# A change to a kernel

A Trainium2 kernel in Tile. Each change is traced through the code before it is run; then its result is given, and at the end why.

## The inputs

From the reference program:

~~~python
D_MODEL = 1024
BATCH = 1
SEQ = 256
DEPTH = 2
D_MIX = D_MODEL
S5_WIDTH = D_MIX // 4
S5_GROUP = 16
S5_NGROUPS = S5_WIDTH // S5_GROUP
S5_STATE = 64
SSD_WIDTH = (3 * D_MIX) // 8
SSD_HEADDIM = 64
SSD_HEADS = SSD_WIDTH // SSD_HEADDIM
SSD_NGROUPS = 2
SSD_STATE = 128
SSD_CHUNK = 128
GDN_WIDTH = D_MIX - S5_WIDTH - SSD_WIDTH
GDN_HEADDIM = 64
GDN_HEADS = GDN_WIDTH // GDN_HEADDIM
GDN_CHUNK = 64
CONV_K = 4
D_FF = 3584
N_EXPERTS = 8
TOP_K = 2
N_DENSE = (DEPTH + 1) // 2
N_MOE = DEPTH // 2
EPS = 1e-6
SSD_CONV_DIM = SSD_WIDTH + 2 * SSD_NGROUPS * SSD_STATE
GDN_CONV_DIM = 3 * GDN_WIDTH
IN_SIZES = (S5_WIDTH, SSD_WIDTH, SSD_CONV_DIM, SSD_HEADS, GDN_CONV_DIM, GDN_WIDTH, GDN_HEADS, GDN_HEADS)
D_IN_PROJ = sum(IN_SIZES)
IN_SPLITS = tuple(sum(IN_SIZES[:i + 1]) for i in range(len(IN_SIZES) - 1))
kernel_name = "hymba_s5_ssd_gdn_moe_trunk"
_first_inputs = setup_inputs
_narrow_inputs = setup_inputs
~~~

The reference program's inputs, by name, type and shape:

~~~text
x: float32 [1, 256, 1024]
norm_mix: float32 [2, 1024]
w_in: float32 [2, 1024, 3090]
w_out: float32 [2, 1024, 1024]
s5_a_re: float32 [2, 16, 64]
s5_a_im: float32 [2, 16, 64]
s5_b_re: float32 [2, 16, 64, 16]
s5_b_im: float32 [2, 16, 64, 16]
s5_c_re: float32 [2, 16, 16, 64]
s5_c_im: float32 [2, 16, 16, 64]
s5_d: float32 [2, 16, 16]
s5_log_step: float32 [2, 16]
s5_w_glu: float32 [2, 256, 256]
s5_norm: float32 [2, 256]
ssd_conv_w: float32 [2, 4, 896]
ssd_conv_b: float32 [2, 896]
ssd_dt_bias: float32 [2, 6]
ssd_a_log: float32 [2, 6]
ssd_d: float32 [2, 6]
ssd_norm: float32 [2, 384]
gdn_conv_w: float32 [2, 4, 1152]
gdn_a_log: float32 [2, 6]
gdn_dt_bias: float32 [2, 6]
gdn_norm: float32 [2, 64]
norm_ffn: float32 [2, 1024]
ff_w_gate: float32 [1, 1024, 3584]
ff_w_up: float32 [1, 1024, 3584]
ff_w_down: float32 [1, 3584, 1024]
moe_router: float32 [1, 1024, 8]
moe_w_gate: float32 [1, 8, 1024, 3584]
moe_w_up: float32 [1, 8, 1024, 3584]
moe_w_down: float32 [1, 8, 3584, 1024]
norm_final: float32 [1024]
~~~

## The kernel

This version passes the check below. Parts that the changes do not touch are left out, as marked.

~~~python
import math
from contextlib import ExitStack, contextmanager
import concourse.bass as bass
import concourse.tile as tile
from concourse import mybir
from concourse._compat import with_exitstack
F32 = mybir.dt.float32
F32R = mybir.dt.float32r
BF = mybir.dt.bfloat16
I32 = mybir.dt.int32
U8 = mybir.dt.uint8
AF = mybir.ActivationFunctionType
OP = mybir.AluOpType
AX = mybir.AxisListType
EPS = 1e-6
D = 1024
S = 256
DFF = 3584
NE = 8
C_U, C_ZS, C_XS, C_B, C_C, C_DT, C_QKV, C_ZG, C_BA = 0, 256, 640, 1024, 1280, 1536, 1542, 2694, 3078
NIN = 3090
RAWN = 2048
# ... lines 23 to 26 left out
S5E = 'GGV'
PRIO = {'s5p0': -400, 'sp0': 50, 'rec0': -150, 'ssdp0': -150, 'inv0': 400, 'zb0': 150, 'qkv0': -50, 'lq0': -400, 'ssd0': 50, 'pair0': -2500, 'pss0': 1000, 'wout0': 150, 's5c0': -400, 'gate0': 150, 'hT0': 150, 'sp1': -1000, 's5c1': 400, 'wout1': -50, 's5p1': 150, 'pss1': 2500, 'tok1': 400, 'z1': 1, 'lq1': -1000, 'rec1': 1000, 'zb1': 2500, 'hT1': -150, 'inv1': 1, 'qkv1': 1, 'gate1': -1000, 'ssdp1': -50, 'ssd1': -150}
# ... lines 29 to 34 stand in the diff
def tile_hymba_trunk(ctx: ExitStack, tc: tile.TileContext, p: dict, out: bass.AP):
    nc = tc.nc
    const = ctx.enter_context(tc.tile_pool(name="const", bufs=1))
    raws_pool = tc.tile_pool(name="raws", bufs=3)
    raws = raws_pool.__enter__()
    psum = ctx.enter_context(tc.tile_pool(name="psum", bufs=1, space=bass.MemoryType.PSUM))
    cur = {}
    class act:
        @staticmethod
        def tile(shape, dt, **kw):
            return cur['p'].tile(shape, dt, **kw)
    @contextmanager
    def scope(name, side="left"):
        old = cur.get('p')
        with tc.tile_pool(name=name, bufs=1, side=side) as pool:
# ... lines 50 to 59 left out
    def stage_pool(name, words, bufs, side="left"):
        with tc.tile_pool(name=name, bufs=bufs, side=side) as pool:
# ... lines 62 to 67 left out
    V, A, G, T = nc.vector, nc.scalar, nc.gpsimd, nc.tensor
    def ps(tag, name, shape=(128, 512), dt=F32):
        return psum.tile(list(shape), dt, tag=tag, name=name, bufs={"P": 2, "S": 2, "G": 4}[tag])
    col_i = act.tile([128, 128], I32, name="col_i")
    G.iota(col_i, pattern=[[1, 128]], base=0, channel_multiplier=0)
    row_i = act.tile([128, 128], I32, name="row_i")
    G.iota(row_i, pattern=[[0, 128]], base=0, channel_multiplier=1)
    ident = const.tile([128, 128], F32, name="ident")
    V.tensor_tensor(out=ident, in0=col_i, in1=row_i, op=OP.is_equal)
# ... lines 77 to 80 left out
    V.tensor_tensor(out=up_inc, in0=col_i, in1=row_i, op=OP.is_ge)
    lo_str = const.tile([128, 128], F32, name="lo_str")
    V.tensor_tensor(out=lo_str, in0=col_i, in1=row_i, op=OP.is_lt)
    neg_bf = const.tile([128, 128], BF, name="neg_bf")
    V.tensor_scalar(out=neg_bf, in0=lo_str, scalar1=-1e30, scalar2=None, op0=OP.mult)
    iota_f = const.tile([128, 128], F32, name="iota_f")
    V.tensor_scalar(out=iota_f, in0=col_i, scalar1=1, scalar2=None, op0=OP.add)
# ... lines 88 to 94 left out
    V.tensor_tensor(out=xr_i, in0=col_i, in1=row_i, op=OP.bitwise_xor)
    up_str = act.tile([128, 128], I32, name="up_str")
    V.tensor_tensor(out=up_str, in0=col_i, in1=row_i, op=OP.is_gt)
# ... lines 98 to 102 left out
        V.tensor_scalar(out=t_i, in0=xr_i, scalar1=lv, scalar2=None, op0=OP.logical_shift_right)
        V.tensor_scalar(out=t_i, in0=t_i, scalar1=1, scalar2=None, op0=OP.is_equal)
        V.tensor_tensor(out=m, in0=t_i, in1=up_str, op=OP.mult)
        lmask[b] = m
    X = const.tile([128, 2, D], F32, name="X")
# ... lines 108 to 140 left out
        pt = ps("S", "ptpar")
# ... lines 142 to 145 left out
        V.tensor_scalar(out=half2, in0=par2[:, :72], scalar1=0.5, scalar2=None, op0=OP.mult)
        columns(rows1, par1[:, 32:114], 82)
        V.tensor_scalar(out=half1[:, 32:112], in0=par1[:, 32:112], scalar1=0.5, scalar2=None, op0=OP.mult)
        V.tensor_scalar(out=half1[:, 112:114], in0=par1[:, 112:114], scalar1=4.0, scalar2=None, op0=OP.mult)
        V.tensor_tensor(out=wr, in0=wr, in1=bc(par1[:, 24:32], NE), op=OP.mult)
    columns(rows0, par1[:, 0:32], 32)
    cur['ring'], cur['pos'] = [lambda: raws.tile([128, RAWN], F32, name="raw", tag="raw")] * 3, 0
# ... lines 153 to 157 left out
    def load(src, k, n, more=None, parts=1):
        slot = cur['ring'][cur['pos'] % len(cur['ring'])]
        cur['pos'] += 1
        r = slot() if callable(slot) else slot
        v = r[:, :k * n].rearrange("p (k n) -> p k n", k=k)
        if more is None:
            src = src.rearrange("(k p) n -> p k n", p=128)
            for o in pieces(k, n, parts):
                nc.sync.dma_start(v[o], src[o])
        else:
            m = more.shape[1]
            nc.sync.dma_start(v[:, :, :n - m], src.rearrange("(k p) n -> p k n", p=128))
            nc.sync.dma_start(v[:, :, n - m:], more.rearrange("(k p) n -> p k n", p=128))
        return v
    def stage(src, on=V):
        k, n = src.shape[1], src.shape[2]
        pool, words = cur['stg']
        if isinstance(pool, list):
            his, los = pool
            h, l = (q[cur['sn'] % len(q)][:, :k * n].rearrange("p (k n) -> p k n", k=k) for q in (his, los))
            cur['sn'] += 1
        else:
            h, l = (pool.tile([128, words], F32R, name=t, tag=t)[:, :k * n].rearrange("p (k n) -> p k n", k=k)
                    for t in ("whi", "wlo"))
        A.activation(out=h, in_=src, func=AF.Copy)
        on.tensor_tensor(out=l, in0=src, in1=h.bitcast(F32), op=OP.subtract)
        return h, l
    def mm3(o, lhs, rhs, start, stop):
        (lh, ll), (rh, rl) = lhs, rhs
        T.matmul(o, lhsT=lh, rhs=rh, start=start, stop=False)
        T.matmul(o, lhsT=lh, rhs=rl, start=False, stop=False)
        T.matmul(o, lhsT=ll, rhs=rh, start=False, stop=stop)
    def rsqrt(a, shape, name, pool=None):
        y = (pool or act).tile(shape, F32, name=name + "_y", tag=f"rsy{shape[1]}", bufs=2)
        t = act.tile(shape, F32, name=name + "_t", tag=f"rst{shape[1]}", bufs=2)
        V.tensor_scalar(out=y.bitcast(I32), in0=a.bitcast(I32), scalar1=-0.5, scalar2=float(0x5f3759df),
                        op0=OP.mult, op1=OP.add)
        for _ in range(3):
# ... lines 196 to 201 left out
        V.tensor_scalar(out=t, in0=x, scalar1=1.0 / math.log(2.0), scalar2=MG, op0=OP.mult, op1=OP.add)
        V.tensor_scalar(out=t, in0=t, scalar1=-MG, scalar2=-126.0, op0=OP.add, op1=OP.max)
        V.tensor_scalar(out=t, in0=t, scalar1=127.0, scalar2=None, op0=OP.min)
        c1 = 0.693359375
        V.scalar_tensor_tensor(out=q, in0=t, scalar=-c1, in1=x, op0=OP.mult, op1=OP.add)
        V.scalar_tensor_tensor(out=q, in0=t, scalar=c1 - math.log(2.0), in1=q, op0=OP.mult, op1=OP.add)
        V.tensor_scalar(out=q, in0=q, scalar1=-0.36, scalar2=0.36, op0=OP.max, op1=OP.min)
        V.tensor_scalar(out=o, in0=q, scalar1=1.0 / 40320, scalar2=None, op0=OP.mult)
        for c in (5040, 720, 120, 24, 6, 2, 1):
            V.scalar_tensor_tensor(out=o, in0=o, scalar=1.0 / c, in1=q, op0=OP.add, op1=OP.mult)
        V.tensor_scalar(out=t.bitcast(I32), in0=t, scalar1=127.0, scalar2=2.0 ** 23, op0=OP.add, op1=OP.mult)
        V.scalar_tensor_tensor(out=o, in0=o, scalar=1.0, in1=t, op0=OP.add, op1=OP.mult)
# ... lines 214 to 219 left out
        V.tensor_tensor(out=a, in0=ss[:, 0:1], in1=ss[:, 1:2], op=OP.add)
        V.tensor_scalar(out=a, in0=a, scalar1=1.0 / D, scalar2=EPS, op0=OP.mult, op1=OP.add)
# ... lines 222 to 229 left out
        V.tensor_tensor(out=a, in0=ss[:, :, 0], in1=ss[:, :, 1], op=OP.add)
        V.tensor_scalar(out=a, in0=a, scalar1=1.0 / D, scalar2=EPS, op0=OP.mult, op1=OP.add)
        return a, rsqrt(a, [128, 2], "xr", pool)
    def along(r, pool):
        pb = ps("G", "prb")
# ... lines 235 to 237 left out
        A.activation(out=rB, in_=pb[:, 0:S], func=AF.Copy)
        return rB
    def rows_T(wcol, pool, scaled=False):
# ... lines 241 to 250 left out
                pt = ps("G", "pthT")
# ... lines 252 to 282 left out
        exact_exp(step, lstep, cpool.tile([128, 32], F32, name="xt"), cpool.tile([128, 32], F32, name="xq"))
# ... lines 284 to 286 left out
        tmp, tmp2, mag, ang, sn, cs, den = (t16(n) for n in ("tmp", "tmp2", "mag", "ang", "sn", "cs", "den"))
        V.tensor_tensor(out=ang, in0=aim, in1=stp, op=OP.mult)
        MG = 12582912.0
        V.tensor_scalar(out=tmp, in0=ang, scalar1=1.0 / (2 * math.pi), scalar2=MG, op0=OP.mult, op1=OP.add)
        V.tensor_scalar(out=tmp, in0=tmp, scalar1=-MG, scalar2=None, op0=OP.add)
        c1 = 6.28125
        c2 = 0.0019350051879882812
# ... lines 294 to 297 left out
        V.tensor_scalar(out=ang, in0=ang, scalar1=PI_, scalar2=-PI_, op0=OP.min, op1=OP.max)
        V.scalar_tensor_tensor(out=tmp2, in0=ang, scalar=-1.0, in1=ang, op0=OP.mult, op1=OP.max)
        V.tensor_scalar(out=tmp2, in0=tmp2, scalar1=-1.0, scalar2=math.pi / 2, op0=OP.mult, op1=OP.add)
        A.activation(out=sn, in_=ang, func=AF.Sin)
        A.activation(out=cs, in_=tmp2, func=AF.Sin)
        ex = t16("ex")
        V.tensor_tensor(out=ex, in0=are, in1=stp, op=OP.mult)
        exact_exp(mag, ex, t16("ext"), t16("exq"))
        V.tensor_tensor(out=s5m4, in0=mag, in1=mag, op=OP.mult)
        V.tensor_tensor(out=s5m4, in0=s5m4, in1=s5m4, op=OP.mult)
        V.memset(s5pre[:, 0, :], 1.0)
        V.memset(s5pim[:, 0, :], 0.0)
        V.tensor_tensor(out=s5pre[:, 1, :], in0=mag, in1=cs, op=OP.mult)
        V.tensor_tensor(out=s5pim[:, 1, :], in0=mag, in1=sn, op=OP.mult)
        V.tensor_tensor(out=den, in0=are, in1=are, op=OP.mult)
        V.tensor_tensor(out=tmp, in0=aim, in1=aim, op=OP.mult)
        V.tensor_tensor(out=den, in0=den, in1=tmp, op=OP.add)
# ... lines 315 to 502 left out
    def layer_mix(l, pm):
# ... lines 504 to 622 left out
        with scope("late", "right"):
# ... lines 624 to 667 left out
            def half(t, b, side):
                return t.rearrange("p h (q s b) -> p h q s b", s=2, b=b)[:, :, :, side, :]
# ... lines 670 to 673 left out
            def put(u, b, src):
                m = lmask[b].rearrange("p (q s b) -> p q s b", s=2, b=b)[:, :, 1, :]
                V.copy_predicated(half(DT[u], b, 1), m.unsqueeze(1).to_broadcast([128, 3, 64 // b, b]), src)
# ... lines 677 to 939 left out
            with scope("ssd"):
# ... lines 941 to 1010 left out
                for n in range(2):
# ... lines 1012 to 1016 left out
                    for j in range(3):
                        wc = par1[:, 102 + 3 * l + j:103 + 3 * l + j]
                        src = pt[:, j * 128:j * 128 + 128]
# ... lines 1020 to 1051 left out
        for n in range(2):
            for f in range(2):
                xs = X[:, n, f * 512:f * 512 + 512]
                V.tensor_tensor(out=xs, in0=xs, in1=accs[n][f], op=OP.add)
        mark(None, l)
    def ffn_dense(hT, pt, beside):
        wg, wu, wd = p['ff_w_gate'][0], p['ff_w_up'][0], p['ff_w_down'][0]
        accs = [[ps("PS"[n], f"acc{n}{f}") for f in range(2)] for n in range(2)]
        for m in range(7):
            gh = act.tile([128, 4, S], F32R, name="gh", bufs=2)
            glo = act.tile([128, 4, S], F32R, name="glo", bufs=2)
            for hf in range(2):
                pg, pu = ps("G", "pfg"), ps("G", "pfu")
                pgu = [(pp, load(w[:, m * 512 + hf * 256:m * 512 + hf * 256 + 256], 8, 256)) for pp, w in ((pg, wg), (pu, wu))]
# ... lines 1066 to 1074 left out
                if m + hf == 0:
                    with tc.high_priority(offset=FF[5]):
                        with using(pt):
                            _, r = rows_rstd()
                            rB = along(r, act)
                sg = act.tile([128, 512], F32, name="sg", tag="sg", bufs=2)
# ... lines 1081 to 1090 left out
            w3 = []
            for c2 in range(2):
                w3.append(stage(load(wd[m * 512 + c2 * 256:m * 512 + c2 * 256 + 256, :], 2, 1024)))
                if m < 6:
                    order = [(c2 * 2 + cc, n, f) for cc in range(2) for n in range(2) for f in range(2)]
                elif FF[1]:
                    order = [(c, n, f) for n in range(2) for f in range(2) for c in range(4)] if c2 else ()
                else:
                    order = [(c, n, f) for n in range(2) for c in range(4) for f in range(2)] if c2 else ()
                for c, n, f in order:
                    mm3(accs[n][f], (gh[:, c, n * 128:n * 128 + 128], glo[:, c, n * 128:n * 128 + 128]),
                        tuple(w[:, c % 2, f * 512:f * 512 + 512] for w in w3[c // 2]),
                        m == 0 and c == 0, m == 6 and c == 3)
        for n in range(2):
# ... lines 1105 to 1116 stand in the diff
        for n in range(2):
            xT = act.tile([128, 2, 4, 128], F32, name="xT", bufs=2)
            for k4 in range(2):
                pt = ps("G", "ptxT")
                for kk in range(4):
                    k = k4 * 4 + kk
                    T.transpose(pt[:, kk * 128:kk * 128 + 128], X[:, n, k * 128:k * 128 + 128], ident)
                o = xT[:, k4].rearrange("p k s -> p (k s)")
                if k4:
                    la = A.activation(out=o, in_=pt, func=AF.Copy)
# ... lines 1127 to 1129 left out
                T.matmul(plg[:, n * 8:n * 8 + 8], lhsT=xT[:, k // 4, k % 4, :], rhs=wr[:, k, :], start=(k == 0), stop=(k == 7))
# ... lines 1131 to 1137 stand in the diff
        sel = act.tile([128, 2, 8], F32, name="sel")
# ... lines 1139 to 1160 left out
        def rest():
# ... lines 1162 to 1167 left out
            V.tensor_reduce(out=cnt[:, 8:9], in_=over, axis=AX.X, op=OP.max)
            V.tensor_copy(r, rr)
            for n in range(2):
                V.tensor_scalar(out=cw[:, n, :], in0=lg[:, n, :], scalar1=t8[:, n, 0:1], scalar2=r[:, n:n + 1], op0=OP.subtract, op1=OP.mult)
            A.activation(out=cw, in_=cw, func=AF.Exp)
            A.activation(out=act.tile([128, 2], F32, name="pre"), in_=cw[:, :, 0], func=AF.Silu)
            V.tensor_tensor(out=cw, in0=cw, in1=sel_bf, op=OP.mult)
            den = act.tile([128, 2], F32, name="den")
            V.tensor_reduce(out=den, in_=cw, axis=AX.X, op=OP.add)
            V.reciprocal(out=den, in_=den)
# ... lines 1178 to 1195 stand in the diff
            v = slot[:, :2048].rearrange("p (k n) -> p k n", k=4)
            for q, w in enumerate((wg, wu)):
# ... lines 1198 to 1226 stand in the diff
        def one_hot(dst, n, e, first, on=G):
            io = iota_f[:, :n].unsqueeze(1).to_broadcast([128, dst.shape[2] // n, n])
# ... lines 1229 to 1313 stand in the diff
                    for q in range(2):
                        T.matmul(pp[64 * q:64 * q + 64], lhsT=x[:, k, :], rhs=w[:, 2 * q + kk, :], start=k == 0, stop=k == 7,
                                 tile_position=(0, 64 * q), skip_group_check=True)
            def few_up(pp, x, w, k2):
                for j in range(4):
                    T.matmul(pp[32 * j:32 * j + 32], lhsT=x[:, 2 * k2 + j % 2, :], rhs=w[:, j, :], start=k2 == 0, stop=k2 == 3,
                             tile_position=(0, 32 * j), skip_group_check=True)
            def gate(pgu, rs):
                sg = act.tile([128, 512], F32, name="sg", tag="sg", bufs=2)
# ... lines 1323 to 1335 stand in the diff
                h = act.tile([128, 4, n], F32, name="hs", tag=tag)
# ... lines 1337 to 1359 stand in the diff
                    for f in range(2):
                        T.matmul(acc[64 * f:64 * f + 64], lhsT=h[:, c, :], rhs=w[:, cc, f * 512:f * 512 + 512],
                                 start=m == 0 and c == 0, stop=m == 6 and c == 3, tile_position=(0, 64 * f), skip_group_check=True)
            def few_down(acc, h, w, c2, m):
                for j in range(4):
                    f, cc = j // 2, j % 2
                    T.matmul(acc[32 * j:32 * j + 32], lhsT=h[:, c2 * 2 + cc, :], rhs=w[:, cc, f * 512:f * 512 + 512],
                             start=m + c2 == 0, stop=m == 6 and c2 == 1, tile_position=(0, 32 * j), skip_group_check=True)
            def put(e, pz, n, f):
                xs = X[:, n, f * 512:f * 512 + 512]
                V.scalar_tensor_tensor(out=xs, in0=pz, scalar=cw[:, n, e:e + 1], in1=xs, op0=OP.mult, op1=OP.add)
            def split(acc, by=None):
                y = act.tile([128, 2, 512], F32R, name="y", tag="y", bufs=3)
                if by is None:
                    A.activation(out=y[:, 0], in_=acc, func=AF.Copy)
                    V.tensor_tensor(out=y[:, 1], in0=acc, in1=y[:, 0].bitcast(F32), op=OP.subtract)
                else:
                    A.activation(out=y[:, 0], in_=acc, func=AF.Identity, scale=by)
                    V.scalar_tensor_tensor(out=y[:, 1], in0=acc, scalar=by, in1=y[:, 0].bitcast(F32), op0=OP.mult, op1=OP.subtract)
                return y
            def final(src, wF):
                ss = act.tile([128, 2, 2], F32, name="ssf")
                for n in range(2):
                    for f in range(2):
                        j = act.tile([128, 512], F32, name="sqj", tag="sg", bufs=2)
                        A.activation(out=j, in_=src(n, f), func=AF.Square, accum_out=ss[:, n, f:f + 1])
                a = ss[:, :, 0]
                V.tensor_tensor(out=a, in0=a, in1=ss[:, :, 1], op=OP.add)
                V.tensor_scalar(out=a, in0=a, scalar1=1.0 / D, scalar2=EPS, op0=OP.mult, op1=OP.add)
                q = rsqrt(a, [128, 2], "xr")
                for n in range(2):
                    o = act.tile([128, D], F32, name="of", tag="y", bufs=3)
                    for f in range(2):
                        V.scalar_tensor_tensor(out=o[:, f * 512:f * 512 + 512], in0=src(n, f), scalar=q[:, n:n + 1],
                                               in1=wF[:, f * 512:f * 512 + 512], op0=OP.mult, op1=OP.mult)
                    (nc.sync, A)[n].dma_start(out[0, n * 128:n * 128 + 128, :], o)
            pzs = {}
            def norm_weight():
# ... lines 1398 to 1503 stand in the diff
                        pzs[n, f] = ps("G", "psc")
                        T.matmul(pzs[n, f], lhsT=ident, rhs=X[:, n, f * 512:f * 512 + 512], start=True, stop=False)
                down(*prev)
# ... lines 1507 to 1548 stand in the diff
    for l in range(2):
        with scope(f"mix{l}") as pm:
            layer_mix(l, pm)
        if l == 0:
            keep = scope("s5w1", "right")
            cur[1] = [None, keep]
            kp = keep.__enter__()
            with stage_pool("stgf", 2048, 2, "right"), scope("ffn") as pm, scope("ffnT", "right") as pt:
# ... lines 1557 to 1559 left out
                with scope("s5p", "right") as p5:
# ... lines 1561 to 1567 left out
        else:
# ... lines 1569 to 1582 stand in the diff
        'ff_w_gate', 'ff_w_up', 'ff_w_down', 'moe_router', 'moe_w_gate', 'moe_w_up', 'moe_w_down', 'norm_final']
_OUTS = [((1, 256, 1024), 'float32')]
def kernel(**inputs):
# ... lines 1586 to 1596 left out
    shape, dtype = _OUTS[0]
# ... lines 1598 to 1602 left out
~~~

## The check

Each version is built for the chip and then run in the instruction-level simulator with its race detector on. The run must end, and the outputs must be finite and agree with the reference within bounds. A version can fail by a data race, a semaphore race, a deadlock, NaN or inf, wrong values, a read of memory that it has not written, or a refusal by the build. The simulator fills memory that was never written with NaN and refuses most reads of bytes that still belong to an earlier tile. Tile gives a tile its slot at its first write; tiles of one tag take their slots in the order in which the code first writes them, while other ready work may be reordered; a deadlock over slots is found when the kernel is built.

## Change 1, to the kernel above

~~~diff
--- before.py
+++ after.py
@@ -29,6 +29,7 @@
 MO = 1
 FF = [1, 1, 1, 1, 2500, 0]
 AT = [0, 2, 5]
+RIGHT = 10
 def bc(ap, n):
     return ap.unsqueeze(2).to_broadcast([ap.shape[0], ap.shape[1], n])
 @with_exitstack
@@ -1105,12 +1106,12 @@
             for f in range(2):
                 xs = X[:, n, f * 512:f * 512 + 512]
                 V.scalar_tensor_tensor(out=xs, in0=accs[n][f], scalar=r[:, n:n + 1], in1=xs, op0=OP.mult, op1=OP.add)
-    def route(split_rows, cw, rk, cnt, r):
+    def route(cw, rk, cnt, r):
         caps = act.tile([1, 8], F32, name="caps")
         G.memset(caps, 64.0)
         for e in range(NE):
-            if SLOTS[e] != 64:
-                G.memset(caps[:, e:e + 1], SLOTS[e] + float(FEW) * (e == MANY))
+            if len(GROUPS[e]) > 1:
+                G.memset(caps[:, e:e + 1], float(sum(n for _, n in GROUPS[e])))
         on_bf = act.tile([128, 128], BF, name="on_bf")
         G.memset(on_bf, 1.0)
         plg = ps("P", "plg")
@@ -1131,7 +1132,6 @@
         with ExitStack() as st:
             if MO:
                 st.enter_context(tc.issue_after(la.ins)), st.enter_context(tc.issue_after(lv.ins))
-            split_rows()
             _, rr = rows_rstd()
         lg = plg[:, 0:16].rearrange("p (n e) -> p n e", n=2)
         t8 = act.tile([128, 2, 8], F32, name="t8")
@@ -1178,18 +1178,25 @@
             V.tensor_tensor(out=den, in0=den, in1=r, op=OP.mult)
             V.tensor_tensor(out=cw, in0=cw, in1=bc(den, 8), op=OP.mult)
         return rest
-    SLOTS = {0: 128, 1: 128, 2: 64, 3: 64, 4: 64, 5: 64, 6: 64, 7: 128}
-    MANY, FEW = 7, 32
+    FEW = 32
+    GROUPS = {e: [(0, 64)] for e in (2, 3, 4, 5, 6)}
+    GROUPS.update({e: [(0, 64), (64, FEW)] for e in (0, 1)})
+    GROUPS[7] = [(0, 64), (64, 64), (128, FEW)]
     BESIDE = [(e, m) for e in (3, 4, 5) for m in range(7)]
-    STEPS = [(e, m) for e in (2, 0) for m in range(7)]
-    STEPS += [x for m in range(7) for x in [(7, m)] + BESIDE[3 * m:3 * m + 3]]
-    STEPS += [(e, m) for e in (1, 6) for m in range(7)]
-    GATHER = {(2, 1): (((0, 0),), 1), (0, 1): (((7, 0), (7, 128)), 1), (7, 0): (((3, 0),), 3), (3, 1): (((4, 0),), 1),
-              (4, 1): (((5, 0),), 1), (5, 4): (((1, 0),), 1), (1, 1): (((6, 0),), 1)}
-    PLACE = {(2, 0): (0, 64), (0, 0): (0, 128), (7, 0): (256, 128), (7, 128): (128, FEW), (3, 0): (64, 64), (4, 0): (0, 64),
-             (5, 0): (64, 64), (1, 0): (0, 128), (6, 0): (0, 64)}
-    def moe():
+    STEPS = [(2, 0), (2, 1), (2, 2), (0, 0), (0, 1), (2, 3), (0, 2), (0, 3), (2, 4), (0, 4), (2, 5), (0, 5), (2, 6), (0, 6)]
+    STEPS += [x for m in range(7) for x in BESIDE[3 * m:3 * m + 1] + [(7, m)] + BESIDE[3 * m + 1:3 * m + 3]]
+    STEPS += [(1, 0), (6, 0), (1, 1), (6, 1), (1, 2), (1, 3), (6, 2), (1, 4), (6, 3), (1, 5), (6, 4), (1, 6), (6, 5), (6, 6)]
+    BATCHES = [[(2, 0)], [(0, 0), (0, 64), (7, 0), (7, 64), (7, 128)], [(3, 0), (4, 0), (5, 0), (6, 0), (1, 0), (1, 64)]]
+    PLACE, BOUNDS = {}, []
+    for batch_ in BATCHES:
+        c_ = sum(PLACE[k_][1] for k_ in PLACE)
+        for e_, f_ in batch_:
+            PLACE[e_, f_] = (sum(v_[1] for v_ in PLACE.values()), dict(GROUPS[e_])[f_])
+        BOUNDS.append((c_, sum(v_[1] for v_ in PLACE.values())))
+    NCOL = BOUNDS[-1][1]
+    def moe(ring):
         wg, wu, wd = p['moe_w_gate'][0], p['moe_w_up'][0], p['moe_w_down'][0]
+        cur['ring'], cur['pos'] = ring, 0
         def load_up(e, m, k2):
             slot = cur['ring'][cur['pos'] % len(cur['ring'])]
             cur['pos'] += 1
@@ -1198,29 +1205,40 @@
                 nc.sync.dma_start(v[:, 2 * q:2 * q + 2], w[e][256 * k2:256 * k2 + 256, m * 512:m * 512 + 512]
                                   .rearrange("(k p) n -> p k n", p=128))
             return v
-        def w_ups(e):
-            return [lambda m=m, k2=k2: load_up(e, m, k2) for m in range(7) for k2 in range(4)]
-        def w_downs(e):
-            return [lambda o=o: load(wd[e][o:o + 256, :], 2, 1024, parts=parts(e, o // 256)) for o in range(0, DFF, 256)]
-        def parts(e, i):
-            return 2 if e == STEPS[-1][0] and i > 11 else 1
-        def w_loads(e):
-            up, down = w_ups(e), w_downs(e)
-            return up[:4] + [f for m in range(1, 7) for f in up[4 * m:4 * m + 4] + down[2 * m - 2:2 * m]] + down[12:]
+        def load_down(e, i):
+            slot = cur['ring'][cur['pos'] % len(cur['ring'])]
+            cur['pos'] += 1
+            v = slot[:, :2048].rearrange("p (k n) -> p k n", k=2)
+            src = wd[e][256 * i:256 * i + 256, :].rearrange("(p k) n -> p k n", k=2)
+            if e == STEPS[-1][0] and i > 11:
+                for k in range(2):
+                    nc.sync.dma_start(v[:, k], src[:, k])
+            else:
+                nc.sync.dma_start(v, src)
+            return v
+        def ups(e, m):
+            return [lambda k2=k2: load_up(e, m, k2) for k2 in range(4)]
+        def downs(e, m):
+            return [lambda i=i: load_down(e, i) for i in (2 * m, 2 * m + 1)]
+        def w_loads(steps):
+            out, prev = [], None
+            for x in steps:
+                out += ups(*x) + (downs(*prev) if prev else [])
+                prev = x
+            return out + downs(*prev)
+        def of_block(g, c):
+            return g[:, 256 * (c // 2) + c % 2:256 * (c // 2) + 256:2]
         wcol = par1[:, 24:32]
-        hn_h = act.tile([128, 2, D], F32R, name="hn_h")
-        hn_l = act.tile([128, 2, D], F32R, name="hn_l")
         cw = act.tile([128, 2, 8], F32, name="cw")
         rk = act.tile([128, 2, 8], F32, name="rkk")
         cnt = act.tile([1, 10], I32, name="cnt")
         r = act.tile([128, 2], F32, name="r")
-        oh = act.tile([128, 2, 256], F32R, name="oh")
+        oh = act.tile([128, 2, NCOL], F32, name="oh")
         RS = {k: i for i, k in enumerate(PLACE)}
         rsl = act.tile([128, len(RS) + 1], F32, name="rsl")
         G.memset(rsl, 1.0)
         cws = rsl[:, len(RS):]
-        xe = act.tile([128, 8, 512], F32R, name="xe")
-        xs = act.tile([128, 8, 128 + FEW], F32, name="xs")
+        xs = act.tile([128, 8, NCOL], F32, name="xs")
         sums = act.tile([128, 2, FEW], F32, name="sums")
         for q in range(2):
             G.tensor_tensor(out=sums[:, q], in0=ident[:, 64 * q:64 * q + 32], in1=ident[:, 64 * q + 32:64 * q + 64], op=OP.add)
@@ -1229,85 +1247,70 @@
             for i in range(2):
                 on.tensor_scalar(out=dst[:, i].rearrange("p (r n) -> p r n", n=n), in0=io, scalar1=rk[:, i, e:e + 1],
                                 scalar2=-float(first), op0=OP.subtract, op1=OP.is_equal)
-        def gather(px, k, oh):
-            for q, src in enumerate((hn_h, hn_l)):
-                for n in range(2):
-                    T.matmul(px, lhsT=src[:, n, k * 128:k * 128 + 128], rhs=oh[:, n, :], start=q + n == 0, stop=q + n == 2)
-        def weigh(hi, lo, px, k):
-            A.activation(out=hi, in_=px, func=AF.Identity, scale=wcol[:, k:k + 1])
-            V.scalar_tensor_tensor(out=lo, in0=px, scalar=wcol[:, k:k + 1], in1=hi.bitcast(F32), op0=OP.mult,
-                                   op1=OP.subtract)
+        def gather(px, k, oh, src):
+            for n in range(2):
+                T.matmul(px, lhsT=src[:, n, k * 128:k * 128 + 128], rhs=oh[:, n, :], start=n == 0, stop=n == 1)
         def turned(oh, **kw):
             ot = act.tile([128, 2, 128], F32R, name="ohT", **kw)
             pt = ps("G", "ptoh", (128, 256))
             for n in range(2):
-                T.transpose(pt[:, n * 128:n * 128 + 128], oh[:, n, :].bitcast(F32), ident)
+                T.transpose(pt[:, n * 128:n * 128 + 128], oh[:, n, :], ident)
             A.activation(out=ot.rearrange("p n s -> p (n s)"), in_=pt, func=AF.Copy)
             return ot
         def rows(e, first=0):
             o, n = PLACE[e, first]
-            return xe[:, :, o:o + 2 * n] if n == 128 else xs[:, :, o:o + n]
-        def take_in(group, on=G):
-            c0, cols = 0, []
-            for e, first in group:
+            return xs[:, :, o:o + n]
+        def take_in(b, on=G):
+            for e, first in BATCHES[b]:
                 o, n = PLACE[e, first]
-                w = 128 if (e, first) != group[-1] else 256 - c0
-                one_hot(oh[:, :, c0:c0 + w], n, e, first, on)
-                cols.append((c0, n, e, first))
-                c0 += w
+                one_hot(oh[:, :, o:o + n], n, e, first, on)
+            c0, c1 = BOUNDS[b]
             def step(k):
                 if k == 7:
-                    for c, n, e, first in cols:
-                        m = 128 if n == 128 else 64
-                        slot_scale(rsl[:m, RS[e, first]:RS[e, first] + 1], oh[:, :, c:c + m])
-                px = ps("G", "pxe", (128, 256))
-                gather(px, k, oh)
-                for c, n, e, first in cols:
-                    x = rows(e, first)[:, k]
-                    if n == 128:
-                        weigh(x[:, :n], x[:, n:], px[:, c:c + n], k)
-                    else:
-                        A.activation(out=x, in_=px[:, c:c + n], func=AF.Identity, scale=wcol[:, k:k + 1])
+                    for e, first in BATCHES[b]:
+                        o, n = PLACE[e, first]
+                        slot_scale(rsl[:64, RS[e, first]:RS[e, first] + 1], oh[:, :, o:o + n])
+                px = ps("G", "pxe")[:, :c1 - c0]
+                gather(px, k, oh[:, :, c0:c1], X)
+                A.activation(out=xs[:, k, c0:c1], in_=px, func=AF.Identity, scale=wcol[:, k:k + 1])
             return [lambda k=k: step(k) for k in range(8)]
         def slot_scale(o, oh, r=r.unsqueeze(2)):
-            m = oh.shape[2]
+            m, k = o.shape[0], oh.shape[2]
             pr = ps("G", "prs", (128, 1))[:m]
-            for n in range(2):
-                T.matmul(pr, lhsT=oh[:, n, :].bitcast(F32), rhs=r[:, n], start=n == 0, stop=n == 1)
+            for i in range(0, m, k):
+                for n in range(2):
+                    T.matmul(pr[i:i + k], lhsT=oh[:, n], rhs=r[:, n], start=n == 0, stop=n == 1,
+                             **(dict(tile_position=(0, i), skip_group_check=True) if k < m else {}))
             A.activation(out=o, in_=pr, func=AF.Copy)
-        def split_rows():
-            for n in range(2):
-                A.activation(out=hn_h[:, n, :], in_=X[:, n, :], func=AF.Copy)
-                V.tensor_tensor(out=hn_l[:, n, :], in0=X[:, n, :], in1=hn_h[:, n, :].bitcast(F32), op=OP.subtract)
         with scope("nrm"):
-            ready = [f() for f in w_loads(STEPS[0][0])[:len(cur['ring'])]]
-            rest = route(split_rows, cw, rk, cnt, r)
-            todo = take_in(((STEPS[0][0], 0),), V)
+            ready = [f() for f in w_loads(STEPS)[:len(ring)]]
+            rest = route(cw, rk, cnt, r)
+            todo = take_in(0, V)
             rest()
             for f in todo:
                 f()
         with scope("experts"):
             def back(e, first=0):
-                od = act.tile([128, 2, 128], F32R, name="od", tag="t2_c")
+                od = act.tile([128, 2, 128], F32, name="od", tag="t2_c")
                 one_hot(od, PLACE[e, first][1], e, first)
                 if e == STEPS[-1][0]:
                     slot_scale(cws, od, cw[:, :, e:e + 1])
-                return turned(od, tag="ohT", bufs=3)
-            def more(e, n, x, first=128):
-                oh = act.tile([128, 2, 128], F32R, name="ohm", tag="t2_c")
+                return turned(od, tag="ohT", bufs=5)
+            def more(e, n, x, x0, first=128):
+                oh = act.tile([128, 2, 128], F32, name="ohm", tag="t2_c")
                 one_hot(oh, n, e, first)
                 for k in range(8):
                     px = ps("G", "pxm", (128, n))
-                    gather(px, k, oh[:, :, :n])
-                    weigh(x[:, k, 0:n], x[:, k, n:], px, k)
+                    gather(px, k, oh[:, :, :n], x0)
+                    A.activation(out=x[:, k], in_=px, func=AF.Identity, scale=wcol[:, k:k + 1])
                 rs = act.tile([128, 1], F32, name="rs", tag="rs", bufs=2)
                 slot_scale(rs, oh)
-                return x, turned(oh, tag="ohT", bufs=3), rs
-            def wide_up(pgu, x, w3, k2):
+                return x, turned(oh, tag="ohT", bufs=5), rs
+            def wide_up(pgu, x, w, k2):
                 for q in range(2):
                     for kk in range(2):
                         k = 2 * k2 + kk
-                        mm3(pgu[q], (x[:, k, 0:128], x[:, k, 128:]), tuple(w[:, 2 * q + kk, :] for w in w3), k == 0, k == 7)
+                        T.matmul(pgu[q], lhsT=x[:, k], rhs=w[:, 2 * q + kk, :], start=k == 0, stop=k == 7)
             def half_up(pp, x, w, k2):
                 for kk in range(2):
                     k = 2 * k2 + kk
@@ -1323,13 +1326,12 @@
                 A.activation(out=sg, in_=pgu[0], func=AF.Silu, scale=rs)
                 V.tensor_tensor(out=sg, in0=sg, in1=pgu[1], op=OP.mult)
                 return sg
-            def turn(sg, tag="ht", bufs=1):
+            def turn(sg, tag):
                 pt = ps("G", "pmt")
                 for c in range(4):
-                    T.transpose(pt[:, c * 128:c * 128 + 128], sg[:, c * 128:c * 128 + 128], ident)
-                h = act.tile([128, 2, 512], F32R, name="ht", tag=tag, bufs=bufs)
-                A.activation(out=h[:, 0], in_=pt, func=AF.Copy)
-                V.tensor_tensor(out=h[:, 1], in0=pt, in1=h[:, 0].bitcast(F32), op=OP.subtract)
+                    T.transpose(pt[:, c * 128:c * 128 + 128], of_block(sg, c), ident)
+                h = act.tile([128, 4, 128], F32, name="ht", tag=tag)
+                A.activation(out=h.rearrange("p c s -> p (c s)"), in_=pt, func=AF.Copy)
                 return h
             def gated(pt, n, tag):
                 v = pt[:, 0:8 * n].rearrange("p (c q s) -> p c q s", c=4, q=2)
@@ -1337,23 +1339,22 @@
                 A.activation(out=h, in_=v[:, :, 0], func=AF.Silu)
                 V.tensor_tensor(out=h, in0=h, in1=v[:, :, 1], op=OP.mult)
                 return h
-            def turn_half(g):
+            def turn_half(g, tag):
                 pt = ps("G", "pmts")
                 for c in range(4):
-                    T.transpose(pt[:, c * 128:c * 128 + 128], g[:, c * 128:c * 128 + 128], ident)
-                return gated(pt, 64, "hs")
+                    T.transpose(pt[:, c * 128:c * 128 + 128], of_block(g, c), ident)
+                return gated(pt, 64, tag)
             def turn_few(g, sm):
                 pt = ps("G", "pmtf")
                 for c in range(4):
-                    T.matmul(pt[:, c * 2 * FEW:c * 2 * FEW + 2 * FEW], lhsT=g[:, c * 128:c * 128 + 128],
+                    T.matmul(pt[:, c * 2 * FEW:c * 2 * FEW + 2 * FEW], lhsT=of_block(g, c),
                              rhs=sm.rearrange("p q s -> p (q s)"), start=True, stop=True)
                 return gated(pt, FEW, "hf")
-            def wide_down(acc, ht, w3, c2, m):
+            def wide_down(acc, h, w, c2, m):
                 for cc in range(2):
                     c = c2 * 2 + cc
                     for f in range(2):
-                        mm3(acc[f], (ht[:, 0, c * 128:c * 128 + 128], ht[:, 1, c * 128:c * 128 + 128]),
-                            tuple(w[:, cc, f * 512:f * 512 + 512] for w in w3), m == 0 and c == 0, m == 6 and c == 3)
+                        T.matmul(acc[f], lhsT=h[:, c], rhs=w[:, cc, f * 512:f * 512 + 512], start=m == 0 and c == 0, stop=m == 6 and c == 3)
             def half_down(acc, h, w, c2, m):
                 for cc in range(2):
                     c = c2 * 2 + cc
@@ -1398,106 +1399,87 @@
                 w = act.tile([128, D], F32, name="wF", tag="ht")
                 A.dma_start(w, p['norm_final'].unsqueeze(0).to_broadcast([128, D]))
                 return w
-            def parts_of(y, ot, n, f, both):
-                r_ = slice(64 * f, 64 * f + 64) if both else slice(None)
+            def parts_of(y, ot, n, f):
+                r_ = slice(64 * f, 64 * f + 64)
                 return [(ot[r_, n, :], y[r_, q]) for q in range(2)]
-            def put_back(e, wide, halves):
+            def put_back(e, halves):
                 hy = [(split(a), ot) for a, ot in halves]
                 def half(f):
-                    def rest(yw):
-                        for n in range(2):
-                            pz = ps("G", "psc")
-                            of = parts_of(yw, wide[1], n, f, False) if wide else []
-                            of += [x for y, ot in hy for x in parts_of(y, ot, n, f, True)]
-                            for j, (o, y) in enumerate(of):
-                                T.matmul(pz, lhsT=o, rhs=y, start=j == 0, stop=j == len(of) - 1)
-                            put(e, pz, n, f)
-                    return rest
-                def of_wide(f):
-                    return split(wide[0][f]) if wide else None
-                y0 = of_wide(0)
-                return [lambda: half(0)(y0), lambda: half(1)(of_wide(1))]
+                    for n in range(2):
+                        pz = ps("G", "psc")
+                        of = [x for y, ot in hy for x in parts_of(y, ot, n, f)]
+                        for j, (o, y) in enumerate(of):
+                            T.matmul(pz, lhsT=o, rhs=y, start=j == 0, stop=j == len(of) - 1)
+                        put(e, pz, n, f)
+                return [lambda: half(0), lambda: half(1)]
+            def put_wide(e, acc, ot):
+                for f in range(2):
+                    y = split(acc[f])
+                    for n in range(2):
+                        pz = ps("G", "psc")
+                        for q in range(2):
+                            T.matmul(pz, lhsT=ot[:, n, :], rhs=y[:, q], start=q == 0, stop=q == 1)
+                        put(e, pz, n, f)
             def stream(ready):
-                steps = STEPS
-                ots, acc, sm, prev, late, todo = {}, {}, {}, None, [], []
+                ots, acc, sm, prev, late = {}, {}, {}, None, []
+                first_put = min(STEPS.index((e, 6)) for e in range(NE)) + 1
+                todo = take_in(1) + take_in(2)
+                per = -(-len(todo) // (2 * first_put - 2))
+                loads = w_loads(STEPS)[len(ready):]
                 ready = list(ready)
-                ups, downs = {e: w_ups(e) for e in range(NE)}, {e: w_downs(e) for e in range(NE)}
-                def take(q):
-                    f = q.pop(0)
-                    return ready.pop(0) if ready else f()
+                def take():
+                    return ready.pop(0) if ready else loads.pop(0)()
                 def gap():
-                    if todo:
-                        todo.pop(0)()
-                def down(e, m, ht, hf):
-                    wide = SLOTS[e] == 128
+                    for f in [todo.pop(0) for _ in todo[:per]]:
+                        f()
+                def down(e, m, hs):
                     if m == 0:
-                        if wide:
-                            acc[e] = [ps("P", f"macc{f}") for f in range(2)]
-                        else:
-                            acc[e] = ps("S", "macc")
-                        if hf is not None:
-                            acc['few'] = ps("S", "maccf")
+                        tags = {1: "S", 2: "PP", 3: "PPS"}[len(GROUPS[e])]
+                        acc[e] = [ps(t, "macc" if n == 64 else "maccf") for t, (_, n) in zip(tags, GROUPS[e])]
                     for c2 in range(2):
-                        w = take(downs[e])
-                        if wide:
-                            wide_down(acc[e], ht, stage(w), c2, m)
-                        else:
-                            half_down(acc[e], ht, w, c2, m)
-                        if hf is not None:
-                            few_down(acc['few'], hf, w, c2, m)
-                        gap()
-                    if (e, m) == steps[-1]:
-                        y = split(acc[e], cws)
+                        w = take()
+                        for a, h, (_, n) in zip(acc[e], hs, GROUPS[e]):
+                            (half_down if n == 64 else few_down)(a, h, w, c2, m)
+                    if (e, m) == STEPS[-1]:
+                        y = split(acc[e][0], cws)
                         for n in range(2):
                             for q in range(2):
                                 for f in range(2):
-                                    o, v = parts_of(y, ots[e, 0], n, f, True)[q]
+                                    o, v = parts_of(y, ots[e, 0], n, f)[q]
                                     T.matmul(pzs[n, f], lhsT=o, rhs=v, start=False, stop=q == 1)
                         final(lambda n, f: pzs[n, f], cur['wF'])
                     elif m == 6:
-                        few = [(acc['few'], ots[e, 128])] if hf is not None else []
-                        if wide:
-                            late.extend(put_back(e, (acc[e], ots[e, 0]), few))
-                        else:
-                            late.extend(put_back(e, None, [(acc[e], ots[e, 0])]))
-                for i, (e, m) in enumerate(steps):
-                    wide, many = SLOTS[e] == 128, e == MANY
-                    if (e, m) in GATHER:
-                        group, n = GATHER[e, m]
-                        fs = take_in(group)
-                        todo += [lambda i=i: [f() for f in fs[i:i + n]] for i in range(0, 8, n)]
-                    pgu = [ps("G", "pmg") for q in range(1 + wide)]
-                    pgf = ps("G", "pmf") if many else None
+                        assert not todo
+                        late.extend(put_back(e, [(a, ots[e, first]) for a, (first, _) in zip(acc[e], GROUPS[e])]))
+                for e, m in STEPS:
+                    pgs = [ps("G", "pmg" if n == 64 else "pmf") for _, n in GROUPS[e]]
                     for k2 in range(4):
-                        w = take(ups[e])
-                        if wide:
-                            wide_up(pgu, rows(e), stage(w), k2)
-                        else:
-                            half_up(pgu[0], rows(e), w, k2)
-                        if many:
-                            few_up(pgf, rows(e, 128), w, k2)
+                        w = take()
+                        for pg, (first, n) in zip(pgs, GROUPS[e]):
+                            (half_up if n == 64 else few_up)(pg, rows(e, first), w, k2)
                         if late and k2 % 2:
                             late.pop(0)()
-                    if m == 0 and many:
-                        sm['few'] = act.tile([128, 2, FEW], F32, name="sr")
-                        G.tensor_scalar(out=sm['few'], in0=sums, scalar1=rsl[:, RS[e, 128]:RS[e, 128] + 1], scalar2=None, op0=OP.mult)
-                    rs = rsl[:, RS[e, 0]:RS[e, 0] + 1]
-                    if wide:
-                        g = gate(pgu, rs)
-                    else:
-                        g = act.tile([128, 512], F32, name="gs", tag="gs")
-                        A.activation(out=g, in_=pgu[0], func=AF.Identity, scale=rs)
-                    if many:
-                        gf = act.tile([128, 512], F32, name="gf")
-                        A.activation(out=gf, in_=pgf, func=AF.Copy)
+                    gs = []
+                    for i, (pg, (first, n)) in enumerate(zip(pgs, GROUPS[e])):
+                        rs = rsl[:, RS[e, first]:RS[e, first] + 1]
+                        g = act.tile([128, 512], F32, name="gs", tag=f"gs{i if n == 64 else 'f'}")
+                        if n == 64:
+                            A.activation(out=g, in_=pg, func=AF.Identity, scale=rs)
+                        else:
+                            V.tensor_copy(g, pg)
+                            if m == 0:
+                                sm[e] = act.tile([128, 2, FEW], F32, name="sr", tag="sr", bufs=2)
+                                G.tensor_scalar(out=sm[e], in0=sums, scalar1=rs, scalar2=None, op0=OP.mult)
+                        gs.append(g)
                     gap()
                     if prev:
                         down(*prev)
+                    gap()
                     if m == 4:
-                        ots[e, 0] = back(e)
-                        if many:
-                            ots[e, 128] = back(e, 128)
-                    prev = (e, m, turn(g) if wide else turn_half(g), turn_few(gf, sm['few']) if many else None)
+                        for first, _ in GROUPS[e]:
+                            ots[e, first] = back(e, first)
+                    prev = (e, m, [turn_half(g, f"hs{i}") if n == 64 else turn_few(g, sm[e])
+                                   for i, (g, (_, n)) in enumerate(zip(gs, GROUPS[e]))])
                 cur['wF'] = norm_weight()
                 for n in range(2):
                     for f in range(2):
@@ -1507,42 +1489,44 @@
             def expert(e, tiles):
                 nt = len(tiles)
                 acc = [[ps("PS"[t], f"macc{t}{f}") for f in range(2)] for t in range(nt)]
-                rest = w_loads(e)
+                rest = w_loads([(e, m) for m in range(7)])
                 def take():
                     return rest.pop(0)()
                 for m in range(8):
                     if m < 7:
                         pp = [[ps("G", "pmg") for q in range(2)] for t in range(nt)]
                         for k2 in range(4):
-                            w3 = stage(take())
+                            w = take()
                             for t in range(nt):
-                                wide_up(pp[t], tiles[t][0], w3, k2)
+                                wide_up(pp[t], tiles[t][0], w, k2)
                         sgs = [gate(pp[t], tiles[t][2]) for t in range(nt)]
                     if m > 0:
                         for c2 in range(2):
-                            w3 = stage(take())
+                            w = take()
                             for t in range(nt):
-                                wide_down(acc[t], hts[t], w3, c2, m - 1)
+                                wide_down(acc[t], hts[t], w, c2, m - 1)
                     if m < 7:
-                        hts = [turn(sg, *at) for sg, at in zip(sgs, (('ht', 1), ('y', 3)))]
+                        hts = [turn(sg, f'gs{t}') for t, sg in enumerate(sgs)]
                 for t in range(nt):
-                    for f in put_back(e, (acc[t], tiles[t][1]), []):
-                        f()
-            def general(e):
-                first = more(e, 128, xe[:, :, :256], 0)
-                n_tok = nc.values_load(cnt[0:1, e:e + 1], min_val=0, max_val=S)
-                with tc.If(n_tok > 128) as c:
-                    expert(e, [first, more(e, 128, xe[:, :, 256:512])])
-                with c.Else():
-                    expert(e, [first])
+                    put_wide(e, acc[t], tiles[t][1])
+            def general(x0, xt):
+                V.tensor_copy(x0, X)
+                for e in range(NE):
+                    first = more(e, 128, xt[0], x0, 0)
+                    n_tok = nc.values_load(cnt[0:1, e:e + 1], min_val=0, max_val=S)
+                    with tc.If(n_tok > 128) as c:
+                        expert(e, [first, more(e, 128, xt[1], x0)])
+                    with c.Else():
+                        expert(e, [first])
+                final(lambda n, f: X[:, n, f * 512:f * 512 + 512], norm_weight())
             over = nc.values_load(cnt[0:1, 8:9], min_val=0, max_val=S)
-            at = cur['pos'], cur['sn']
+            at = cur['pos']
             with tc.If(over > 0) as c:
-                for e in [e for e, m in STEPS if m == 0]:
-                    general(e)
-                final(lambda n, f: X[:, n, f * 512:f * 512 + 512], norm_weight())
+                cur['ring'], cur['pos'] = ring[:-2], 0
+                general(ring[-1].rearrange("p (n d) -> p n d", n=2),
+                        [ring[-2][:, 1024 * t:1024 * t + 1024].rearrange("p (k s) -> p k s", k=8) for t in range(2)])
             with c.Else():
-                cur['pos'], cur['sn'] = at
+                cur['ring'], cur['pos'] = ring, at
                 stream(ready)
     stgm = stage_pool("stgm", 1024, 3)
     stgm.__enter__()
@@ -1569,14 +1553,10 @@
             stgm.__exit__(None, None, None)
             raws_pool.__exit__(None, None, None)
             with tc.tile_pool(name="ringa", bufs=1) as raws1, tc.tile_pool(name="ringc", bufs=1) as raws3, scope("moe"), \
-                    tc.tile_pool(name="ringb", bufs=1, side="right") as raws2, \
-                    tc.tile_pool(name="stg", bufs=1, side="right") as stg:
-                ring2 = [raws2.tile([128, RAWN], F32, name=f"ringb{i}") for i in range(5)]
-                ring = [(raws1 if i < 3 else raws3).tile([128, RAWN], F32, name=f"ringa{i}") for i in range(5)]
-                cur['ring'], cur['pos'] = ring2 + ring, 0
-                his, los = stg.tile([128, 3, 2048], F32R, name="his"), stg.tile([128, 2, 2048], F32R, name="los")
-                cur['stg'], cur['sn'] = ([[his[:, i] for i in range(3)], [los[:, i] for i in range(2)]], 2048), 0
-                moe()
+                    tc.tile_pool(name="ringb", bufs=1, side="right") as raws2:
+                ring = [raws2.tile([128, RAWN], F32, name=f"ringb{i}") for i in range(RIGHT)]
+                ring += [(raws1 if i < 3 else raws3).tile([128, RAWN], F32, name=f"ringa{i}") for i in range(5)]
+                moe(ring)
 _INS = ['x', 'norm_mix', 'w_in', 'w_out', 's5_a_re', 's5_a_im', 's5_b_re', 's5_b_im', 's5_c_re', 's5_c_im',
         's5_d', 's5_log_step', 's5_w_glu', 's5_norm', 'ssd_conv_w', 'ssd_conv_b', 'ssd_dt_bias', 'ssd_a_log',
         'ssd_d', 'ssd_norm', 'gdn_conv_w', 'gdn_a_log', 'gdn_dt_bias', 'gdn_norm', 'norm_ffn',
~~~

### Trace

1. Hunks in order.
- `RIGHT = 10` is a new constant.
- `route` loses `split_rows`; `caps` now comes from `GROUPS`.
- Experts become groups of 64 and 32 slots. `STEPS` is re-ordered, and `BATCHES`, `PLACE`, `BOUNDS` and `NCOL` are computed.
- `load_down` uses a `(p k)` row order and `of_block` takes strided columns. `w_loads` takes steps.
- `hn_h`, `hn_l` and `xe` go. `oh` and `xs` become F32 with `NCOL` columns. `gather` reads `X` itself.
- `slot_scale` gains column tiles. The single matmuls are plain F32.
- New tags are `gs0`, `gs1`, `gsf`, `hs0` and `hs1`; `sr` gets 2 buffers and `ohT` gets 5.
- `stream` holds `todo = take_in(1) + take_in(2)`, worked off by `gap()`.
- The `stg` pool is replaced by a ring of 15 tiles. `general` reuses the last two.

2. Placement by hand. Batch 0: (2,0) at 0..64. Batch 1: (0,0) at 64, (0,64) at 128, (7,0) at 160, (7,64) at 224, (7,128) at 288, ending at 320. Batch 2: (3,0) 320, (4,0) 384, (5,0) 448, (6,0) 512, (1,0) 576, (1,64) 640, ending at 672. `BOUNDS` is (0,64), (64,320), (320,672). The widest gather is 352 columns, inside one PSUM bank of 512 fp32.

3. Space. Old right side: 5 × 8192 + 24576 + 16384 = 81920 bytes; new: 10 × 8192 = 81920. On the left, `xs` is 8 × 672 × 4 = 21504, the same as the old `xe` plus `xs` (16384 + 5120). `oh` grows by 3328, `ohT` by 2048, and `gs`/`hs`/`sr` by a few KiB, against 16384 freed with `hn_h` and `hn_l`. Space shrinks overall.

4. Does the down projection keep its rows matched? Block c of `of_block` holds columns 256·(c//2) + 2p + c%2. `load_down(e, 2m + c2)` puts row 512m + 256·c2 + 2p + k in partition p. With c = 2·c2 + cc and k = cc they agree. The end bound gives 128 elements for c = 0 and also for c = 1 (1..255).

5. Ring order. `w_loads(STEPS)` gives 4 ups, then the 2 downs of the previous step. `stream` takes 4, then 2 inside `down(*prev)`. The first 15 items fill slots 0..14; `cur['pos']` is restored to 15, so item 15 reuses slot 0 after item 0's readers in program order. These are fixed tiles and the dependencies are tracked. The order matches.

6. Accumulator slots. Expert 2 takes S and expert 0 takes P, P. Expert 7 takes P, P, S only in the step after (7,0), when `down(0,6)` has split expert 0's sums. Experts 3, 4 and 5 follow each other in the other S bank. Expert 1 takes P, P after `down(7,6)`, and 6 takes S. For `y`, expert 7 needs three of three buffers, and `late` is emptied in the next step's k2 = 1 and 3. `ohT` peaks at 4 live (4's one, 7's three) out of 5. No slot cycle appears.

7. `slot_scale` for a 32-slot group: m = 64, k = 32, a pair of matmuls to `pr[0:32]` and a pair to `pr[32:64]`, with tile positions 0 and 32. The Trainium skill's PSUM page says `first_mm` clears per bank and quadrant, so the second leaves the first intact. Output start partitions equal the column tiles.

8. Reading `X` for the gathers raises an ordering question: could `put` change `X` before a gather? The first `put` follows `down(2,6)`, and `assert not todo` stands there. There are 16 entries; `first_put` = 12 + 1 = 13; `per` = ceil(16 / 24) = 1. With two `gap()` calls per step, 16 entries are gone after step 7, before step 13. That side holds.

9. The other side: is each batch gathered before its expert reads it? `STEPS` begins (2,0), (2,1), (2,2), (0,0). The writer of `xs[:, k, 64:320]` is `A.activation(out=xs[:, k, c0:c1], ...)` in `step(k)` of batch 1. `take_in(1)` itself only writes the one-hots; the eight steps sit in `todo`.
- Step 0: the ups read batch 0, written in scope "nrm". Its first gap runs k = 0, its second k = 1.
- Step 1: k = 2 and 3.
- Step 2: k = 4 and 5.
- Step 3, (0,0): before any gap, the loop over k2 calls `half_up(pg, rows(0, 0), w, k2)` and `few_up` with `rows(0, 64)`. At k2 = 3 these read k = 6 and 7, that is `xs[:, 6, 64:160]` and `xs[:, 7, 64:160]`.
Only k = 0..5 have been written.

10. Could something else fill them? `down` no longer calls `gap()`. The slice `todo[:per]` is one entry with `per` = 1. `late` is empty. `xs` has no memset. The k = 6 gather comes in step 3's first `gap()`, after the matmuls in program order, so Tile records it as a write after a read and cannot move it ahead. The read therefore finds bytes with no writer under this tile, on every schedule.

11. A companion: `slot_scale` for batch 1 runs at k = 7, in step 3's second gap. Step 3's `A.activation(out=g, in_=pg, func=AF.Identity, scale=rs)` reads `rsl`, which still holds 1.0 from `G.memset(rsl, 1.0)`. The gate scale of (0,0) and the first `sr` would be wrong but finite. This comes just after step 9's read.

12. Batch 2 is complete after step 7 and first used at step 14, so it is in time. The `general` branch writes `xt` wholly in `more` before use and copies `X` to `x0` first; it does not use `xs`. Which branch the drawn inputs take rests on lines left out, but the 64, 96 and 160 caps look meant to keep `stream` the ordinary one.

13. Weighing. Step 9 is certain whenever `stream` runs: expert 0's first up projection takes two of its eight row blocks from `xs` before they exist. Those bytes lie in a region that earlier scopes may have used, so a refusal of the read is the likeliest form. The wrong scale of step 11 comes later. The forecast is a failure by a read of unwritten memory.

Verdict before the run: it reads memory that it has not written, or goes out of bounds (chance of passing: 4 in 100).

### Result

The version read memory that it had not written, or went out of bounds.

~~~text
RuntimeError: Attempt to read data for sbuf tensor xs_7035 (id: 773) accessed memory that's potentially conflicting with
  - vT_5056 (line 46, id: 526)
~~~

## Trying a fix

Step 9 of the trace found this: tensor `xs_7035` is read where its bytes still belong to `vT_5056`, an earlier scope's tile. With `per` = 1, blocks 6 and 7 come late; `per` must also meet expert 0's first read. Two entries per gap also cures step 11 and keeps `STEPS`.

~~~diff
--- before.py
+++ after.py
@@ -1425,5 +1425,6 @@
                 first_put = min(STEPS.index((e, 6)) for e in range(NE)) + 1
                 todo = take_in(1) + take_in(2)
-                per = -(-len(todo) // (2 * first_put - 2))
+                first_read = min(STEPS.index((e, 0)) for e, _ in BATCHES[1])
+                per = max(-(-len(todo) // (2 * first_put - 2)), -(-8 // (2 * first_read)))
                 loads = w_loads(STEPS)[len(ready):]
                 ready = list(ready)
~~~

`first_read` is 3, so `per` becomes max(1, 2) = 2. Batch 1 and its slot scales finish in the fourth gap, before step 3; batch 2 finishes in the eighth, before step 14, and `assert not todo` still holds. No tile is added. More `G` PSUM tiles pass through each gap, but each is drained at once. What remains is a hidden fault in the final phase or a numerical bound on the new plain F32 path; both look less likely than a pass. Chance of passing: 86 in 100.

The patched version passed the check.

The run confirms that finishing batch 1 before step 3 is enough in the simulator; the patched version was not run on a chip. The patch cures the order and adds no wait of its own. It gives up some of the spread: the 16 entries fill eight gaps, not sixteen. `per` still has no term for batch 2's first reader at index 14, and `assert not todo` guards only the first `put`; a re-ordered `STEPS` that reads batch 2 earlier could need such a term.

## Why change 1 failed

Deciding rule: a batch that is gathered over the gaps must be finished before its first reader, and `per` was sized only for the first `put` (code); the checker refuses bytes of an earlier tile (message).

Before the change, `GATHER` started expert 0's gathers at (2, 1), six steps ahead of (0, 0), and `down` called `gap()` too.

A chip would be harmed: by program order the matmuls multiply leftover bytes, so expert 0's sums would be wrong (not run).

The trace in hindsight. The forecast was right, by the right cause. Step 9 decided it, and it holds on recount: six gathers stand before the fourth step. Step 12 rested partly on left-out lines, guessing from the caps that `stream` is the ordinary branch; step 3 left the last few KiB unsummed. The result bears out step 13: the read was refused. Step 11's second fault, `rsl` still 1.0 at (0, 0), is absent in the patched version, where `step(7)` runs in the second step's last gap.

To carry over. When gathers are spread over the gaps of a software pipeline, count the gaps before each batch's first reader as well as those before the source is overwritten. A rate derived from one deadline need not meet the other.
